# A change to a kernel

A Trainium2 kernel in raw Bass. Each change is traced through the code before it is run; then its result is given, and at the end why.

## The inputs

From the reference program:

~~~python
D_MODEL = 1024
BATCH = 1
SEQ = 512
DEPTH = 1
GMLP_WIDTH = 512
GMLP_GROUPS = 4
GMLP_GROUP_DIM = GMLP_WIDTH // GMLP_GROUPS
CHUNK = 128
ATTN_PATTERNS = ((128, 1), (512, 4), (2048, 16))
N_ATTN_GROUPS = len(ATTN_PATTERNS)
HEADS_PER_GROUP = 4
HEAD_DIM = 128
ATTN_GROUP_WIDTH = HEADS_PER_GROUP * HEAD_DIM
ATTN_WIDTH = N_ATTN_GROUPS * ATTN_GROUP_WIDTH
ROPE_DIM = HEAD_DIM // 4
ROPE_THETA = 500000.0
N_BRANCHES = 2
D_FF = 4 * D_MODEL
D_IN = 2 * GMLP_WIDTH + 3 * ATTN_WIDTH + N_BRANCHES * D_MODEL
NORM_EPS = 1e-6
MASK_VALUE = -1e30
DEPTH_2 = 2
CHUNK_2 = 64
N_MIXERS = 4
N_A = len(range(0, DEPTH_2, N_MIXERS))
N_B = len(range(1, DEPTH_2, N_MIXERS))
N_C = len(range(2, DEPTH_2, N_MIXERS))
N_D = len(range(3, DEPTH_2, N_MIXERS))
EPS = 1e-6
Q_BLOCK = 128
MLA_HEADS = 16
MLA_NOPE = 64
MLA_ROPE = 32
MLA_QK = MLA_NOPE + MLA_ROPE
MLA_V = 64
MLA_Q_RANK = 384
MLA_KV_RANK = 256
ROPE_BASE = 10000.0
ML_HEADS = 4
ML_QK = D_MODEL // 8
ML_V = D_MODEL // 4
def setup_inputs(seed=0):
    out = dict(first_inputs(seed))
    for name, value in second_inputs(seed + 1).items():
        if name != "x":
            out[name + "_2"] = value
    return out
def setup_inputs(seed=0):
    import zlib
    import numpy as np
    out = dict(_drawn_inputs(seed))
    spreads = {}
    factors = {'b_gate': 8.0,
     'ln_v_bias': 4.227,
     'norm_mix_2': 4.472,
     'norm_ffn_2': 3.105,
     'mla_q_norm_2': 8.0,
     'mla_kv_norm_2': 8.0,
     'mla_q_gain_2': 8.0,
     'mla_k_gain_2': 8.0,
     'mlstm_head_norm_2': 8.0}
    for name, (base, spread) in spreads.items():
        noise = np.random.default_rng([zlib.crc32(name.encode()), seed]).standard_normal(out[name].shape)
        drawn = base * np.exp(spread * noise) if base else spread * noise
        out[name] = __import__('jax').numpy.asarray(drawn.astype(out[name].dtype))
    for name, factor in factors.items():
        out[name] = (out[name] * factor).astype(out[name].dtype)
    return out
~~~

## The kernel

This version passes the check below. Parts that the changes do not touch are left out, as marked.

~~~python
from contextlib import ExitStack
import concourse.bass as bass
from concourse import mybir
P = 128
S = 512
D = 1024
NT = S // P
KD = D // P
UC = 2048
GW = 512
NG = 3
NH = 4
# ... lines 13 to 18 left out
LH, LQK, LV = 4, 128, 256
# ... lines 20 to 31 left out
MUL, ADD, SUB, MAXOP, BYP = ALU.mult, ALU.add, ALU.subtract, ALU.max, ALU.bypass
class Count:
    def __init__(self, handle):
        self.sem, self.base = handle, 0
    def at(self, n):
        return self.base + n
    def passed(self, n):
        self.base += n
# ... lines 40 to 49 left out
def mm3(pe, out, ah, al, bh, bl, start, stop):
    pe.matmul(out, ah, bh, start=start, stop=False)
    pe.matmul(out, ah, bl, start=False, stop=False)
    return pe.matmul(out, al, bh, start=False, stop=stop)
def plan_units(A):
# ... lines 55 to 65 left out
    at = {}
# ... lines 67 to 91 left out
        at[name] = len(units)
# ... lines 93 to 95 left out
        at[name] = len(units)
# ... lines 97 to 118 left out
    hq, hv = LH * LQK, LH * LV
    for h in range(LH):
# ... lines 121 to 129 left out
def build(nc, A, out, stop_after=99):
    with ExitStack() as ctx:
        def sb(name, shape, dt=F32):
            return ctx.enter_context(nc.sbuf_tensor(name, shape, dt))
        def count(name):
            return Count(ctx.enter_context(nc.semaphore(name)))
        units, at = plan_units(A)
# ... lines 137 to 143 left out
        RAW = sb("raw_weights", [P, 2, UC])
        WH = sb("weights_hi", [P, 2, UC], F32R)
        WL = sb("weights_lo", [P, 2, UC], F32R)
        NTH = sb("norm_T_hi", [P, KD, S], F32R)
        NTL = sb("norm_T_lo", [P, KD, S], F32R)
        AH = sb("act_T_hi", [P, 8, S], F32R)
        AL = sb("act_T_lo", [P, 8, S], F32R)
        X = sb("residual", [P, NT, D])
        IDENT = sb("ident", [P, P])
        MASK = sb("masks", [P, NG, MW], BF16)
        CM = sb("chunk_masks", [P, 2, S])
        COLS = sb("gain_columns", [P, 10, KD])
# ... lines 156 to 163 stand in the diff
        NACOL = SM[:, 416:432].rearrange("p (t h) -> p t h", t=NT)
        PS = ctx.enter_context(nc.psum_tensor("psum", [P, 8, 512], F32))
        (C_PRE, C_MLP, C_N0, C_F0, C_N1, C_F1, C_HEAD, C_GATE) = range(8)
        C_MISC, NCOL = 9, 9 * KD + QR // P + KVR // P
        def col(which, k):
            return COLS[:, which, k:k + 1]
# ... lines 170 to 175 left out
        stage_ld = count("stage_params_landed")
        c_cast = count("masks_cast")
# ... lines 178 to 182 left out
        tp = count("transposed")
        th = count("T_hi_made")
        tl = count("T_lo_made")
        ev = count("psum_evacuated")
        v1 = count("vector_step")
# ... lines 188 to 205 left out
        a1 = count("act_step")
        bcd = count("rows_broadcast")
        norm_counts = (sq, smk, xn, a1, ms, rt, rs, tp, th, tl)
# ... lines 209 to 217 left out
        def split_hi(act, u):
# ... lines 219 to 222 left out
            act.activation(WH[:, u % 2, 0:c], RAW[:, u % 2, 0:c], ACT.Copy).then_inc(w_hi, 1)
        def split_lo(dve, u):
            dve.wait_ge(w_hi, u + 1)
            c = units[u].cols
            dve.tensor_tensor(WL[:, u % 2, 0:c], RAW[:, u % 2, 0:c],
                              WH[:, u % 2, 0:c].bitcast(F32), SUB).then_inc(w_lo, 1)
# ... lines 229 to 233 left out
        def group_T(pe, u, off, step, kt, bank, srch, srcl, k0=0, width=S, ready=None):
            for k in range(kt):
                if ready:
                    ready(pe, k)
                w = slice(off + k * step, off + k * step + P)
                mm = mm3(pe, PS[:, bank, 0:width], WH[:, u % 2, w], WL[:, u % 2, w],
                         srch[:, k0 + k, :], srcl[:, k0 + k, :], k == 0, k == kt - 1)
            return mm.then_inc(gemm, 1)
        def group_N(pe, u, off, step, n, kt, out_ap, t, srch, srcl, k0=0, ready=None):
            for k in range(kt):
                if ready:
                    ready(pe, k)
                w = slice(off + k * step, off + k * step + n)
                tt = slice(t * P, t * P + P)
                mm = mm3(pe, out_ap, srch[:, k0 + k, tt], srcl[:, k0 + k, tt],
                         WH[:, u % 2, w], WL[:, u % 2, w], k == 0, k == kt - 1)
            return mm.then_inc(gemm, 1)
        def init_stage():
            rows = SCR[:, 4096:4096 + P]
            with nc.Block() as block:
                @block.sync
                def _(sp):
# ... lines 256 to 258 left out
                    sp.wait_ge(stage_ld.sem, 10 * 16)
                    load_unit(sp, 1)
                    sp.dma_start(MRAW, A["c_masks"]).then_inc(c_cast.sem, 16)
                    sp.dma_start(CM[:, :, :], A["c_cm"]).then_inc(c_cast.sem, 16)
                    sp.wait_ge(param.sem, 2 * 16)
                @block.scalar
                def _(act):
                    for row, v in ((8 * C_PRE, A["norm_mix_pre"][0]), (8 * C_MLP, A["norm_mlp_pre"][0]),
# ... lines 267 to 271 left out
                        act.dma_start(rows[row:row + n, :], v.rearrange("(k p) -> k p", p=P)).then_inc(stage_ld.sem, 16)
                    split_hi(act, 0)
                @block.tensor
                def _(pe):
                    pe.wait_ge(stage_ld.sem, 10 * 16)
                    pe.wait_ge(param.sem, 2 * 16)
                    pe.transpose(PS[:, 0, 0:NCOL], rows[0:NCOL, :], IDENT[0:NCOL, 0:NCOL]).then_inc(tp.sem, 1)
                @block.vector
                def _(dve):
                    split_lo(dve, 0)
                    dve.wait_ge(tp.sem, 1)
                    dve.tensor_copy(COLS[:, :, :].rearrange("p a k -> p (a k)")[:, 0:NCOL], PS[:, 0, 0:NCOL]).then_inc(v1.sem, 1)
            param.passed(32)
            stage_ld.passed(10 * 16)
            v1.passed(1); tp.passed(1)
        def norm_steps(which, bank0):
            XN = SCR[:, 0:NT * D].rearrange("p (t d) -> p t d", t=NT)
            ssum, mean, root, rstd = (SM[:, i * NT:i * NT + NT] for i in range(4))
            sq, smk, xn, a1, ms, rt, rs, tp, th, tl = (c.copy() for c in norm_counts)
            for c, n in zip(norm_counts, (2, 2, 2, 2, 1, 1, 1, KD, KD, KD)):
                c.passed(n)
            def bank(k):
                return PS[:, (bank0 + k) % 8, :]
            def norm_act(act):
# ... lines 296 to 301 left out
                for t in (1, 3):
                    act.activation(XN[:, t, :], X[:, t, :], ACT.Copy, scale=rstd[:, t:t + 1]).then_inc(a1.sem, 1)
                for k in range(KD):
                    act.wait_ge(tp.sem, tp.at(k + 1))
                    act.activation(NTH[:, k, :], bank(k), ACT.Copy,
                                   scale=col(which, k)).then_inc(th.sem, 1)
            def norm_dve(dve):
                for t in (2, 3):
                    dve.tensor_tensor_reduce(XN[:, t, :], X[:, t, :], X[:, t, :], 1.0, 0.0, MUL, ADD,
# ... lines 311 to 313 left out
                dve.tensor_scalar(mean, ssum, 1.0 / D, EPS, MUL, ADD).then_inc(ms.sem, 1)
# ... lines 315 to 319 left out
                for k in range(KD):
                    dve.wait_ge(th.sem, th.at(k + 1))
                    dve.scalar_tensor_tensor(NTL[:, k, :], bank(k), col(which, k),
                                             NTH[:, k, :].bitcast(F32), MUL, SUB).then_inc(tl.sem, 1)
            def norm_pe(pe):
                for t in range(NT):
                    if t % 2 == 0:
                        pe.wait_ge(xn.sem, xn.at(t // 2 + 1))
                    else:
                        pe.wait_ge(a1.sem, a1.at(t // 2 + 1))
                    for k in range(KD):
                        mm = pe.transpose(bank(k)[:, t * P:t * P + P], XN[:, t, k * P:k * P + P], IDENT[:, :])
                        if t == NT - 1:
                            mm.then_inc(tp.sem, 1)
# ... lines 334 to 336 left out
        def gmlp():
# ... lines 338 to 350 left out
            with nc.Block() as block:
                @block.sync
                def _(sp):
                    sp.dma_start(LG, A["ln_v_gain"][0:1, :].to_broadcast([P, GW])).then_inc(stage_ld.sem, 16)
                    sp.dma_start(LB, A["ln_v_bias"][0:1, :].to_broadcast([P, GW])).then_inc(stage_ld.sem, 16)
                    sp.dma_start(WS, A["w_spatial"][0].rearrange("g t s -> t g s")).then_inc(stage_ld.sem, 16)
                    sp.dma_start(BS, A["b_spatial"].to_broadcast([P, 4, P])).then_inc(stage_ld.sem, 16)
# ... lines 358 to 360 left out
                def _(pe):
                    norm_pe(pe)
                    for j in range(2):
                        u = u0 + j
                        pe.wait_ge(w_lo, u + 1)
                        for t in range(NT):
                            group_N(pe, u, 0, 256, 256, KD, PS[:, 4 + t, 256 * j:256 * j + 256], t, NTH, NTL,
                                    ready=ready if j == t == 0 else None)
                    for j in range(2):
                        pe.wait_ge(w_lo, u0 + 2 + j + 1)
                        for c in range(2):
                            group_T(pe, u0 + 2 + j, c * P, 256, KD, 2 * j + c, NTH, NTL)
                    pe.wait_ge(stage_ld.sem, stage_ld.at(64))
                    pe.wait_ge(ev.sem, ev.at(4))
                    for g in range(4):
                        mm = pe.transpose(PS[:, 4, g * P:g * P + P], WS[:, g, :], IDENT[:, :])
                    mm.then_inc(tp.sem, 1)
                    pe.wait_ge(v1.sem, v1.at(6))
                    for g in range(4):
# ... lines 380 to 382 left out
                        mm.then_inc(tp.sem, 1)
                @block.scalar
                def _(act):
# ... lines 386 to 388 left out
                    for t in range(NT):
                        act.wait_ge(gemm, g0 + 4 + t + 1)
                        act.activation(VG[:, t, :], PS[:, 4 + t, :], ACT.Gelu_apprx_tanh).then_inc(ev.sem, 1)
                    split_hi(act, u0 + 3)
                    for g in range(4):
# ... lines 394 to 397 left out
                        act.activation(UT[:, g, :], PS[:, g, :], ACT.Gelu_apprx_tanh).then_inc(ev.sem, 1)
                    split_hi(act, u0 + 4)
                    for g in range(4):
                        act.wait_ge(xn.sem, xn.at(g + 1))
                        act.activation(AH[:, g, :], TMP[:, g, :], ACT.Copy).then_inc(th.sem, 1)
                @block.vector
                def _(dve):
# ... lines 405 to 407 left out
                    for t in range(NT):
                        dve.wait_ge(ev.sem, ev.at(t + 1))
# ... lines 410 to 415 left out
                    dve.tensor_scalar(ve, mv[:, :, 1], EPS, None, ADD).then_inc(v1.sem, 1)
                    split_lo(dve, u0 + 3)
                    dve.wait_ge(c_cast.sem, c_cast.at(32))
# ... lines 419 to 422 left out
                    for t in range(NT):
                        mm = dve.tensor_scalar(VG[:, t, :], VG[:, t, :], mv[:, t, 0:1], rstd[:, t:t + 1], SUB, MUL)
                    mm.then_inc(v1.sem, 1)
                    dve.wait_ge(v1.sem, v1.at(4))
                    dve.wait_ge(stage_ld.sem, stage_ld.at(64))
                    dve.tensor_tensor(VG, VG, LG.unsqueeze(1).to_broadcast([P, NT, GW]), MUL).then_inc(v1.sem, 1)
                    dve.wait_ge(tp.sem, tp.at(1))
# ... lines 430 to 432 left out
                    dve.tensor_tensor(VG, VG, LB.unsqueeze(1).to_broadcast([P, NT, GW]), ADD).then_inc(v1.sem, 1)
                    split_lo(dve, u0 + 4)
                    for g in range(4):
                        dve.wait_ge(tp.sem, tp.at(g + 2))
                        dve.wait_ge(ev.sem, ev.at(4 + g + 1))
                        v = PS[:, (5, 6, 7, 4)[g], :].rearrange("p (c t) -> p c t", c=NT)
                        dve.tensor_tensor(TMP[:, g, :].rearrange("p (c t) -> p c t", c=NT), v,
                                          BS[:, g, :].unsqueeze(1).to_broadcast([P, NT, P]), ADD).then_inc(a1.sem, 1)
                        dve.wait_ge(a1.sem, a1.at(g + 1))
                        dve.tensor_tensor(TMP[:, g, :], TMP[:, g, :], UT[:, g, :], MUL).then_inc(xn.sem, 1)
                    for g in range(4):
                        dve.wait_ge(th.sem, th.at(g + 1))
                        dve.tensor_tensor(AL[:, g, :], TMP[:, g, :], AH[:, g, :].bitcast(F32), SUB).then_inc(tl.sem, 1)
            smk.passed(1); c_cast.passed(32)
            stage_ld.passed(64); ev.passed(8); tp.passed(5); v1.passed(6); rt.passed(1)
            ms.passed(4); xn.passed(4); th.passed(4); tl.passed(4); bcd.passed(1); a1.passed(4)
        def dilated():
# ... lines 450 to 471 left out
            with nc.Block() as block:
                @block.sync
                def _(sp):
                    sp.dma_start(COS, A["c_cos1"]).then_inc(stage_ld.sem, 16)
                    sp.dma_start(SIN, A["c_sin1"]).then_inc(stage_ld.sem, 16)
# ... lines 477 to 479 left out
                def _(pe):
                    def fill(h, f):
# ... lines 482 to 485 left out
                        if n >= 2:
                            pe.wait_ge(ev.sem, ev.at(n - 1))
# ... lines 488 to 518 left out
                    def values(h, t):
                        i, js = NT * h + t, tiles(t)
                        if t == 0:
                            pe.wait_ge(ev.sem, ev.at(NFILL * (h + 1)))
# ... lines 523 to 539 left out
                    for h in range(NH):
                        more = h + 1 < NH
                        for t in range(NT):
# ... lines 543 to 545 left out
                            else:
                                pe.wait_ge(w_lo, ug + t // 2 + 1)
                                pe.wait_ge(ev.sem, ev.at(NFILL * NH + t - 1))
# ... lines 549 to 559 left out
                def _(act):
                    def evac(h, f):
# ... lines 562 to 566 left out
                        if f < 6:
                            act.activation(QK[:, h % 2, f // 2, f % 2, :], bank, ACT.Copy).then_inc(ev.sem, 1)
                        elif f < 8:
                            act.activation(VN[:, h % 2, 2 * (f - 6):2 * (f - 6) + 2, 0:256],
                                           bank.rearrange("p (t e) -> p t e", t=2), ACT.Copy).then_inc(ev.sem, 1)
                        else:
                            act.activation(VN[:, h % 2, :, 256:384], bank.rearrange("p (t e) -> p t e", t=NT),
                                           ACT.Copy).then_inc(ev.sem, 1)
                    def store(h):
                        act.wait_ge(otd.sem, otd.at(h + 1))
                        act.activation(AH[:, 4 + h, :], PS[:, 6, :], ACT.Copy).then_inc(th.sem, 1)
                    for f in range(NFILL):
                        evac(0, f)
                    for h in range(NH):
                        more = h + 1 < NH
                        for t in range(NT):
# ... lines 583 to 590 left out
                            for b in (0, 2):
                                act.wait_ge(ptr.sem, ptr.at(3 * i + b + 1))
                                w = min(512, m - 512 * b)
                                act.activation(PT[:, 512 * b:512 * b + w], PS[:, 2 + b, 0:w], ACT.Copy).then_inc(pte.sem, 1)
# ... lines 595 to 597 left out
                            else:
# ... lines 599 to 601 left out
                                act.activation(GATE[:, t, :], PS[:, (NFILL * NH + t) % 2, :], ACT.Copy).then_inc(ev.sem, 1)
                    store(NH - 1)
                @block.vector
                def _(dve):
                    def behind(h, f):
# ... lines 607 to 613 left out
                        dve.wait_ge(ev.sem, ev.at(NFILL * h + f + 1))
# ... lines 615 to 619 left out
                        dve.tensor_tensor(z, z, R1, ADD).then_inc(ropes.sem, 1)
                        dve.wait_ge(ropes.sem, ropes.at(r + 1))
                    def store(h):
                        dve.wait_ge(th.sem, th.at(h + 1))
                        dve.tensor_tensor(AL[:, 4 + h, :], PS[:, 6, :], AH[:, 4 + h, :].bitcast(F32), SUB).then_inc(tl.sem, 1)
                    dve.wait_ge(stage_ld.sem, stage_ld.at(32))
                    for f in range(NFILL):
                        behind(0, f)
                    for h in range(NH):
                        more = h + 1 < NH
                        for t in range(NT):
# ... lines 631 to 633 left out
                            for g in range(NG):
# ... lines 635 to 637 left out
                                dve.tensor_tensor_reduce(SB[:, o:o + w], PS[:, 2 + g, 0:w], MASK[:, g, m0:m0 + w],
                                                         1.0, -3.0e38, ADD, MAXOP, mx[:, g:g + 1]).then_inc(smk.sem, 1)
                                o += w
                            dve.wait_ge(smk.sem, smk.at(NG * (i + 1)))
                            dve.tensor_reduce(mall, mx, AX.X, MAXOP).then_inc(a1.sem, 1)
                            dve.wait_ge(a1.sem, a1.at(i + 1))
# ... lines 644 to 665 left out
        def gates():
# ... lines 667 to 669 left out
            with nc.Block() as block:
# ... lines 671 to 675 left out
                def _(pe):
                    n = 4
                    for j in range(2):
                        for q in range(0 if j else 2, 4):
                            u = u0 + 6 * j + q
                            pe.wait_ge(w_lo, u + 1)
                            for c in range(2):
                                if n >= 8:
                                    pe.wait_ge(ev.sem, ev.at(n - 8 + 1 if n - 8 < 8 else 8))
                                group_T(pe, u, c * P, 256, KD, n % 8, NTH, NTL)
                                n += 1
                        for b in range(2):
                            u = u0 + 6 * j + 4 + b
                            pe.wait_ge(w_lo, u + 1)
                            for c in range(4):
                                pe.wait_ge(ev.sem, ev.at(8 * j + 4 * b + c + 1))
# ... lines 692 to 813 left out
        def ffn(which, name, up, down, gain, last=False):
# ... lines 815 to 824 left out
            with nc.Block() as block:
# ... lines 826 to 874 left out
                def hi(act, i, d):
# ... lines 876 to 878 left out
                    act.activation(WH[:, u % 2, :], RAW[:, u % 2, :], ACT.Copy).then_inc(w_hi, 1)
                @block.scalar
                def _(act):
                    norm_act(act)
                    with act.Fori(0, NF) as i:
                        for d in range(2):
                            hi(act, i, d)
                            for f in (2 * d, 2 * d + 1):
# ... lines 887 to 891 left out
                                act.activation(AH[:, f, :], HS[:, f, :], ACT.Copy).then_inc(fh.sem, 1)
                        for d in range(2, 4):
                            hi(act, i, d)
                def lo(dve, i, d):
                    u = u0 + d + 1
                    dve.wait_ge(w_hi, i * 4 + (u + 1))
                    dve.tensor_tensor(WL[:, u % 2, :], RAW[:, u % 2, :], WH[:, u % 2, :].bitcast(F32),
                                      SUB).then_inc(w_lo, 1)
                @block.vector
                def _(dve):
# ... lines 902 to 905 left out
                    with dve.Fori(0, NF) as i:
                        for d in range(2):
                            lo(dve, i, d)
                            for f in (2 * d, 2 * d + 1):
                                dve.wait_ge(fh.sem, i * 4 + fh.at(f + 1))
                                dve.tensor_tensor(AL[:, f, :], HS[:, f, :], AH[:, f, :].bitcast(F32), SUB).then_inc(fl.sem, 1)
                        for d in range(2):
                            lo(dve, i, 2 + d)
                            for t in range(NT):
                                dve.wait_ge(gemm, i * per_step + (gb + 4 + 4 * d + t + 1))
                                z = ACC[:, t, 512 * d:512 * d + 512]
                                dve.tensor_tensor(z, PS[:, t, :], z, ADD).then_inc(acc_s.sem, 1)
# ... lines 918 to 925 left out
            with nc.Block() as block:
# ... lines 927 to 933 left out
                def _(dve):
                    dve.wait_ge(stage_ld.sem, stage_ld.at(16))
# ... lines 936 to 938 left out
                    dve.tensor_scalar(mean, ssum, 1.0 / D, EPS, MUL, ADD).then_inc(ms.sem, 1)
# ... lines 940 to 943 left out
                    for t in range(NT):
                        dve.scalar_tensor_tensor(X[:, t, :], TMP[:, t, :], rstd[:, t:t + 1], X[:, t, :], MUL, ADD).then_inc(resid.sem, 1)
            resid.passed(NT); stage_ld.passed(16); sq.passed(NT)
            ms.passed(1); rt.passed(1); rs.passed(1); v1.passed(NT)
        def mla_down():
# ... lines 949 to 956 left out
            with nc.Block() as block:
                loads(block, u0, u0 + 3)
                @block.tensor
                def _(pe):
# ... lines 961 to 970 left out
                    for k in range(5):
# ... lines 972 to 978 left out
                        mm.then_inc(tp.sem, 1)
                @block.scalar
                def _(act):
# ... lines 982 to 997 left out
                    for k in range(5):
                        act.wait_ge(tp.sem, tp.at(k + 1))
                        act.activation(AH[:, k, :], PS[:, k, :], ACT.Copy, scale=col(C_MISC, k)).then_inc(th.sem, 1)
                @block.vector
                def _(dve):
# ... lines 1003 to 1006 left out
                    dve.tensor_scalar(mean[:, 0:4], ssum[:, 0:4], 1.0 / QR, EPS, MUL, ADD).then_inc(ms.sem, 1)
# ... lines 1008 to 1015 left out
                    dve.tensor_scalar(mean[:, 4:8], ssum[:, 4:8], 1.0 / KVR, EPS, MUL, ADD).then_inc(ms.sem, 1)
# ... lines 1017 to 1021 left out
                    for k in range(5):
                        dve.wait_ge(th.sem, th.at(k + 1))
                        dve.scalar_tensor_tensor(AL[:, k, :], PS[:, k, :], col(C_MISC, k),
                                                 AH[:, k, :].bitcast(F32), MUL, SUB).then_inc(tl.sem, 1)
            sq.passed(8); ms.passed(2); rt.passed(2); rs.passed(2); xn.passed(12)
            tp.passed(5); th.passed(5); tl.passed(5)
        def mla():
# ... lines 1029 to 1073 left out
            order = fills[0] + fills[1] + heads01
# ... lines 1075 to 1081 left out
            for job in order:
# ... lines 1083 to 1089 left out
            with nc.Block() as block:
                @block.sync
                def _(sp):
                    sp.dma_start(ROPE, A["c_rope2"]).then_inc(stage_ld.sem, 16)
                    for j, name in enumerate(("mla_q_gain_2", "mla_k_gain_2")):
                        sp.dma_start(G[:, j, :], A[name][0:1, MNOPE:MQK].to_broadcast([P, MROPE])).then_inc(stage_ld.sem, 16)
# ... lines 1096 to 1101 left out
                def _(pe):
                    def job(what):
                        m = idx[what]
                        if m >= 2:
                            pe.wait_ge(ev.sem, ev.at(emptied[m - 2]))
                            if order[m - 2][0] == "out":
                                pe.wait_ge(tl.sem, tl.at(order[m - 2][1] + 1))
# ... lines 1109 to 1117 left out
                        elif kind == "tr":
# ... lines 1119 to 1122 left out
                            mm.then_inc(tp.sem, 1)
                        else:
# ... lines 1125 to 1127 left out
                            mm.then_inc(tp.sem, 1)
                    def scores(n):
                        pe.wait_ge(ev.sem, ev.at(emptied[idx[("tr", 1, n)]]))
# ... lines 1131 to 1137 left out
                    def turn(n):
                        pe.wait_ge(pex.sem, pex.at(4 * n + 4))
                        for c in range(3):
                            q = 3 * n + c
                            if c == 0 and n:
                                pe.wait_ge(a1.sem, a1.at(n))
# ... lines 1144 to 1150 left out
                    def values(n):
                        pe.wait_ge(pte.sem, pte.at(2 * n + 2))
                        pe.wait_ge(a1.sem, a1.at(n + 1))
# ... lines 1154 to 1177 left out
                def _(act):
                    def empty(what):
                        m = idx[what]
                        src = PS[:, bank(m), :]
                        if what[0] == "q":
                            g, t = what[1:]
                            act.wait_ge(gemm, gb + 8 * g + t + 1)
                            act.activation(QK[:, g % 2, 0, t, :, :].rearrange("p h e -> p (h e)"), src[:, 0:384], ACT.Copy).then_inc(ev.sem, 1)
                        elif what[0] == "kv":
# ... lines 1187 to 1189 left out
                            act.activation(QK[:, g % 2, 1, t, :, 0:MNOPE], kv[:, :, 0:MNOPE], ACT.Copy).then_inc(ev.sem, 1)
                            act.activation(VN[:, g % 2, t, :, :], kv[:, :, MNOPE:MNOPE + MV], ACT.Copy).then_inc(ev.sem, 1)
                        elif what[0] == "tr":
                            j, h = what[1:]
                            act.wait_ge(tp.sem, tp.at(turned[m]))
                            act.activation((QT, KT)[j][:, h % 2, :], src[0:MQK, :], ACT.Copy, scale=GC[:, j:j + 1]).then_inc(ev.sem, 1)
                        else:
                            act.wait_ge(tp.sem, tp.at(turned[m]))
                            act.activation(NTH[:, what[1], :], src, ACT.Copy).then_inc(ev.sem, 1)
                    def squares(g, j):
# ... lines 1200 to 1204 left out
                        act.wait_ge(ev.sem, ev.at(emptied[idx[("kv" if j else "q", g, NT - 1)]]))
# ... lines 1206 to 1238 left out
                    for n in range(MH):
# ... lines 1240 to 1243 left out
                        for k in (0, 2):
# ... lines 1245 to 1248 left out
                            act.activation(PT[:, 4 * k * P:w * P], PS[:, 3 + (3 * n + k) % 2, 0:(w - 4 * k) * P], ACT.Copy).then_inc(pte.sem, 1)
# ... lines 1250 to 1264 left out
                def _(dve):
                    def shared_rope(g):
                        if g >= 2:
                            dve.wait_ge(tp.sem, tp.at(turned[idx[("tr", 1, 4 * g - 5)]]))
                        dve.tensor_copy(QK[:, g % 2, 1, :, :, MNOPE:MQK], KR.unsqueeze(2).to_broadcast([P, NT, 4, MROPE])).then_inc(xn.sem, 1)
                    def sums(g, j):
                        dve.wait_ge(sq.sem, sq.at(2 * g + j + 1))
                        dve.tensor_reduce(ssum[:, 16 * j:16 * j + 16], SQ.rearrange("p (r e) -> p r e", e=MQK), AX.X, ADD).then_inc(ms.sem, 1)
                    def means(g):
                        dve.wait_ge(ms.sem, ms.at(3 * g + 2))
                        dve.tensor_scalar(mean, ssum, 1.0 / MQK, EPS, MUL, ADD).then_inc(ms.sem, 1)
# ... lines 1276 to 1281 left out
                    def rotate(g):
# ... lines 1283 to 1289 left out
                        for j in range(2):
                            x1, x2 = QK[:, g % 2, j, :, :, 64:80], QK[:, g % 2, j, :, :, 80:96]
                            dve.tensor_tensor(x1, RT[:, 4 * j], RT[:, 4 * j + 1], SUB).then_inc(ropes.sem, 1)
                            dve.tensor_tensor(x2, RT[:, 4 * j + 2], RT[:, 4 * j + 3], ADD).then_inc(ropes.sem, 1)
                    def mask(n):
                        if n:
                            dve.wait_ge(ptr.sem, ptr.at(3 * n))
                        for t in S_AT:
# ... lines 1298 to 1300 left out
                            dve.tensor_tensor_reduce(SB[:, off[t]:off[t] + w], PS[:, b, c:c + w], CM[:, 0, S - w:S], 1.0, -3.0e38,
                                                     ADD, MAXOP, mx[:, t:t + 1]).then_inc(smk.sem, 1)
# ... lines 1303 to 1311 left out
                    def out_lo(pair):
                        m = idx[("out", pair)]
                        dve.wait_ge(ev.sem, ev.at(emptied[m]))
                        dve.tensor_tensor(NTL[:, pair, :], PS[:, bank(m), :], NTH[:, pair, :].bitcast(F32), SUB).then_inc(tl.sem, 1)
# ... lines 1316 to 1319 left out
                    dve.wait_ge(stage_ld.sem, stage_ld.at(48))
# ... lines 1321 to 1334 left out
                    for n in range(MH):
# ... lines 1336 to 1339 left out
                        dve.tensor_copy(PT[:, 4 * P:8 * P], PS[:, 3 + (3 * n + 1) % 2, :]).then_inc(a1.sem, 1)
# ... lines 1341 to 1358 left out
            stage_ld.passed(48); tl.passed(8); ropes.passed(16); tp.passed(turned[-1]); ev.passed(emptied[-1])
            for s in (smk, sc, pex):
                s.passed(4 * MH)
            ptr.passed(3 * MH); pte.passed(2 * MH)
            for s in (a1, ond, pvd, smx, rcp):
                s.passed(MH)
            xn.passed(4); sq.passed(8); ms.passed(12); rt.passed(4); rs.passed(4); v1.passed(9); fs.passed(4); fr.passed(32)
        def mlstm():
            u0 = at["mlstm"]
            gb = groups_total[u0 - 1]
            NTRI = NT * (NT + 1) // 2
            HS = SCR[:, 0:4096].rearrange("p (t e) -> p t e", t=NT)
            OG = SCR[:, 4096:8192].rearrange("p (t e) -> p t e", t=NT)
            QK = SCR[:, 8192:10240].rearrange("p (b j s) -> p b j s", b=2, j=2)
            VN = SCR[:, 10240:12288].rearrange("p (b t e) -> p b t e", b=2, t=NT)
            ZB = SCR[:, 12288:13568]
# ... lines 1375 to 1381 stand in the diff
            S_AT = {3: (2, 0), 2: (3, 0), 0: (3, 3 * P), 1: (4, 0)}
            order = [("f", 0, f) for f in range(6)]
            for h in range(LH):
                order += [("f", h + 1, f) for f in range(2) if h + 1 < LH]
                order += [("out", 2 * h - 2 + i) for i in range(2) if h]
                order += [("f", h + 1, f) for f in range(2, 6) if h + 1 < LH]
            order += [("out", 2 * LH - 2 + i) for i in range(2)]
            idx = {job: m for m, job in enumerate(order)}
            def groups_behind(h, f):
                return gb + 10 * h + (2, 4, 5, 6, 8, 10)[f]
            norm_act, norm_dve, norm_pe, ready = norm_steps(C_N1, 0)
            with nc.Block() as block:
                @block.sync
# ... lines 1395 to 1401 stand in the diff
                @block.tensor
                def _(pe):
                    norm_pe(pe)
                    def job(what):
                        m = idx[what]
                        bank = m % 2
                        if m >= 2:
                            pe.wait_ge(ev.sem, ev.at(m - 1))
                            if order[m - 2][0] == "out":
                                pe.wait_ge(tl.sem, tl.at(order[m - 2][1] + 1))
                        if what[0] == "f":
# ... lines 1413 to 1415 left out
                            if f // 2 == 1:
                                group_T(pe, u, (f % 2) * KD * P, P, KD, bank, NTH, NTL)
                            else:
                                for i in range(2):
                                    group_N(pe, u, 0, LV, LV, KD, PS[:, bank, i * LV:i * LV + LV], 2 * (f % 2) + i, NTH, NTL,
# ... lines 1421 to 1427 left out
                    def scores(h):
                        pe.wait_ge(ev.sem, ev.at(idx[("f", h, 3)] + 1))
# ... lines 1430 to 1447 left out
                    def values(h):
# ... lines 1449 to 1451 left out
                            pe.wait_ge(ond.sem, ond.at(h))
                        for t in range(NT):
                            for j in range(t + 1):
                                mm = pe.matmul(PS[:, 6 + t // 2, (t % 2) * LV:(t % 2) * LV + LV],
                                               PT[:, off[t] + j * P:off[t] + j * P + P], VN[:, h % 2, j, :],
                                               start=j == 0, stop=j == t)
# ... lines 1458 to 1468 stand in the diff
                    for t in range(NT):
                        for c, r in ((0, RNA), (4, RNM)):
                            mm = pe.transpose(PS[:, 6, 8 * t + c:8 * t + c + 4], r[:, t * P:t * P + P], IDENT[0:LH, 0:LH])
                    mm.then_inc(tp.sem, 1)
                    for f in range(3, 6):
                        job(("f", 0, f))
                    pe.wait_ge(v1.sem, v1.at(11))
                    for h in range(LH):
                        more = h + 1 < LH
# ... lines 1478 to 1492 left out
                    for i in range(2):
                        job(("out", 2 * LH - 2 + i))
                @block.scalar
                def _(act):
                    norm_act(act)
                    def empty(what):
                        m = idx[what]
                        bank = PS[:, m % 2, :]
                        if what[0] == "f":
# ... lines 1502 to 1505 left out
                            two = slice(2 * (f % 2), 2 * (f % 2) + 2)
                            pair = bank.rearrange("p (t e) -> p t e", t=2)
                            if f < 2:
                                act.activation(VN[:, h % 2, two, :], pair, ACT.Copy).then_inc(ev.sem, 1)
                            elif f < 4:
                                act.activation(QK[:, h % 2, f - 2, :], bank, ACT.Copy, scale=(1.0, float(LQK) ** -0.5)[f - 2]).then_inc(ev.sem, 1)
                            else:
                                act.activation(OG[:, two, LV * h:LV * h + LV], pair, ACT.Sigmoid).then_inc(ev.sem, 1)
                        else:
                            k = what[1]
# ... lines 1516 to 1522 stand in the diff
                        act.activation(row, row, ACT.Tanh, scale=1.0 / CAP).then_inc(a1.sem, 1)
                    act.wait_ge(a1.sem, a1.at(3))
                    act.activation(LF, LF, ACT.Exp, scale=-CAP).then_inc(a1.sem, 1)
                    act.wait_ge(a1.sem, a1.at(4))
                    act.activation(LF, LF, ACT.Ln, bias=1.0).then_inc(a1.sem, 1)
# ... lines 1528 to 1534 stand in the diff
                    for h in range(LH):
                        more = h + 1 < LH
                        for i, t in enumerate(S_AT):
                            w = (t + 1) * P
                            act.wait_ge(smx.sem, smx.at(4 * h + i + 1))
# ... lines 1540 to 1544 left out
                        for c in (0, 2):
# ... lines 1546 to 1549 left out
                            act.activation(PT[:, 4 * c * P:w * P], PS[:, 2 + c, 0:(w - 4 * c) * P], ACT.Copy).then_inc(pte.sem, 1)
# ... lines 1551 to 1561 left out
                                           accum_out=ssum[:, t:t + 1]).then_inc(sq.sem, 1)
                        act.wait_ge(ms.sem, ms.at(h + 1))
                        act.activation(root, mean, ACT.Sqrt).then_inc(rt.sem, 1)
                        if more:
                            empty(("f", h + 1, 5))
                    for i in range(2):
# ... lines 1568 to 1573 stand in the diff
                    def out_lo(k):
                        m = idx[("out", k)]
# ... lines 1576 to 1592 stand in the diff
                    dve.wait_ge(v1.sem, v1.at(6))
                    dve.tensor_tensor_scan(RNM, RA, RA, 0.0, MAXOP, MAXOP).then_inc(v1.sem, 1)
                    dve.wait_ge(v1.sem, v1.at(7))
                    dve.tensor_scalar(RNA, RNM, -1.0, None, MUL).then_inc(v1.sem, 1)
                    dve.wait_ge(v1.sem, v1.at(8))
                    dve.tensor_tensor(RNM, NB, RNA, ADD).then_inc(v1.sem, 1)
                    dve.tensor_copy(AROW[:, :], RA).then_inc(v1.sem, 1)
                    lo(0, 2)
                    dve.wait_ge(a1.sem, a1.at(6))
                    dve.tensor_copy(NACOL, PS[:, 6, 0:32].rearrange("p (t n) -> p t n", t=NT)[:, :, 0:4]).then_inc(v1.sem, 1)
                    lo(0, 4)
                    for h in range(LH):
                        more = h + 1 < LH
# ... lines 1606 to 1608 left out
                        for t in S_AT:
                            w = (t + 1) * P
                            dve.tensor_tensor(ZB[:, off[t]:off[t] + w], PS[:, 5, 0:w], CM[:, 1, S - w:S], ADD).then_inc(smx.sem, 1)
                        if more:
                            lo(h + 1, 0)
                        for i, t in enumerate(S_AT):
# ... lines 1615 to 1619 left out
                            dve.tensor_tensor_reduce(z, PS[:, b, c:c + w], z, 1.0, 0.0, MUL, ADD, den[:, t:t + 1]).then_inc(smk.sem, 1)
# ... lines 1621 to 1637 left out
                        e = slice(LV * h, LV * h + LV)
# ... lines 1639 to 1643 left out
                        dve.tensor_scalar(mean, ssum, 1.0 / LV, EPS, MUL, ADD).then_inc(ms.sem, 1)
# ... lines 1645 to 1647 left out
                        for t in range(NT):
                            dve.scalar_tensor_tensor(HS[:, t, e], HS[:, t, e], rstd[:, t:t + 1], OG[:, t, e],
                                                     MUL, MUL).then_inc(xn.sem, 1)
                    for i in range(2):
                        out_lo(2 * LH - 2 + i)
            for s in (smk, sc, pex, smx, sq, xn):
# ... lines 1654 to 1660 stand in the diff
                @block.sync
                def _(sp):
                    sp.dma_start(out[0].rearrange("(t p) d -> p t d", p=P), X[:, :, :]).then_inc(stored.sem, 16)
                    sp.wait_ge(stored.sem, stored.at(16))
                    sp.wait_ge(w_ld[0], 16)
                    sp.wait_ge(w_ld[1], 16)
# ... lines 1667 to 1687 left out
def constants():
# ... lines 1689 to 1707 left out
        return (np.arange(S, dtype=np.float32)[:, None] * inv[None, :]).astype(np.float64)
# ... lines 1709 to 1714 left out
    sel = np.zeros((LH, LH, P), np.float32)
    for h in range(LH):
# ... lines 1717 to 1719 left out
_INS = ["x", "norm_mix_pre", "w_in", "b_gate", "ln_v_gain", "ln_v_bias", "w_spatial", "b_spatial",
# ... lines 1721 to 1723 left out
        "mlstm_w_in_2", "mlstm_w_if_2", "mlstm_b_if_2", "mlstm_head_norm_2", "mlstm_w_o_2",
# ... lines 1725 to 1740 left out
    for i, (shape, dtype) in enumerate(_OUTS):
# ... lines 1742 to 1747 left out
~~~

## The check

Each version is built for the chip and then run in the instruction-level simulator with its race detector on. The run must end, and the outputs must be finite and agree with the reference within bounds. A version can fail by a data race, a semaphore race, a deadlock, NaN or inf, wrong values, a read of memory that it has not written, or a refusal by the build. The simulator fills memory that was never written with NaN and refuses most reads of bytes that still belong to an earlier tile.

## Change 1, to the kernel above

~~~diff
--- before.py
+++ after.py
@@ -156,8 +156,8 @@
         SCR = sb("scratch", [P, 16384])
         MRAW = SCR[:, 10240:10240 + NG * MW]
         SM = sb("small", [P, 512])
-        WFH = sb("gate_weights_hi", [P, 64], F32R)
-        WFL = sb("gate_weights_lo", [P, 64], F32R)
+        WFH = sb("gate_weights_hi", [P, KD, 36], F32R)
+        WFL = sb("gate_weights_lo", [P, KD, 36], F32R)
         SEL = SCR[0:LH, 15360:15872].rearrange("p (h n) -> p h n", h=LH)
         AROW = SCR[0:LH, 15872:16384]
         EM = SM[:, 400:416].rearrange("p (t h) -> p t h", t=NT)
@@ -1375,7 +1375,7 @@
             PT = SCR[:, 13568:14848]
             JUNK = SCR[:, 14848:15104]
             WR = SCR[:, 4096:4160].rearrange("p (k n) -> p k n", k=KD)
-            BI = SCR[0:LH, 4160:4162]
+            BI = (SCR[0:LH, 4160:4161], SCR[32:32 + LH, 4160:4161])
             GI, LF, NB, RA, RNA, RNM, ONE = (SCR[0:LH, 512 + 512 * i:1024 + 512 * i] for i in range(7))
             den, dab, dmx, rden, ssum, mean, root, rstd = (SM[:, 200 + 4 * i:204 + 4 * i] for i in range(8))
             off = [t * (t + 1) // 2 * P for t in range(NT)]
@@ -1395,7 +1395,7 @@
                 def _(sp):
                     sp.dma_start(WR, A["mlstm_w_if_2"][0].rearrange("(k p) n -> p k n", p=P)).then_inc(stage_ld.sem, 16)
                     for c in range(2):
-                        sp.dma_start(BI[:, c:c + 1], A["mlstm_b_if_2"][0:1, LH * c:LH * c + LH].rearrange("o n -> n o")).then_inc(stage_ld.sem, 16)
+                        sp.dma_start(BI[c], A["mlstm_b_if_2"][0:1, LH * c:LH * c + LH].rearrange("o n -> n o")).then_inc(stage_ld.sem, 16)
                     sp.dma_start(SEL[:, :, :], A["c_sel"]).then_inc(stage_ld.sem, 16)
                     for u in range(u0, u0 + 12):
                         load_unit(sp, u + 2)
@@ -1458,11 +1458,9 @@
                         mm.then_inc(pvd.sem, 1)
                     job(("f", 0, 0))
                     pe.wait_ge(v1.sem, v1.at(1))
-                    for c in range(2):
-                        for k in range(KD):
-                            w = slice(8 * k + 4 * c, 8 * k + 4 * c + 4)
-                            mm = mm3(pe, PS[0:LH, 2 + c, :], WFH[:, w], WFL[:, w], NTH[:, k, :], NTL[:, k, :], k == 0, k == KD - 1)
-                        mm.then_inc(tp.sem, 1)
+                    for k in range(KD):
+                        mm = mm3(pe, PS[0:36, 2, :], WFH[:, k, :], WFL[:, k, :], NTH[:, k, :], NTL[:, k, :], k == 0, k == KD - 1)
+                    mm.then_inc(tp.sem, 1)
                     job(("f", 0, 1))
                     job(("f", 0, 2))
                     pe.wait_ge(v1.sem, v1.at(9))
@@ -1516,7 +1514,10 @@
                             act.wait_ge(otd.sem, otd.at(k + 1))
                             act.activation(AH[:, k, :], bank, ACT.Copy, scale=col(C_HEAD, k)).then_inc(ev.sem, 1)
                     act.wait_ge(stage_ld.sem, stage_ld.at(64))
-                    act.activation(WFH[:, :], SCR[:, 4096:4160], ACT.Copy).then_inc(a1.sem, 1)
+                    act.wait_ge(c_cast.sem, c_cast.at(2))
+                    for c in range(2):
+                        mm = act.activation(WFH[:, :, 32 * c:32 * c + LH], WR[:, :, LH * c:LH * c + LH], ACT.Copy)
+                    mm.then_inc(a1.sem, 1)
                     empty(("f", 0, 0))
                     for c, row in enumerate((GI, LF)):
                         act.wait_ge(v1.sem, v1.at(2 + c))
@@ -1528,7 +1529,7 @@
                     empty(("f", 0, 1))
                     empty(("f", 0, 2))
                     empty(("f", 0, 3))
-                    act.wait_ge(tp.sem, tp.at(3))
+                    act.wait_ge(tp.sem, tp.at(2))
                     act.activation(EM, PS[:, 6, 0:32].rearrange("p (t n) -> p t n", t=NT)[:, :, 4:8], ACT.Exp).then_inc(a1.sem, 1)
                     empty(("f", 0, 4))
                     empty(("f", 0, 5))
@@ -1568,6 +1569,9 @@
                         empty(("out", 2 * LH - 2 + i))
                 @block.vector
                 def _(dve):
+                    dve.memset(WFH[:, :, :].bitcast(F32), 0.0)
+                    dve.memset(WFL[:, :, :].bitcast(F32), 0.0).then_inc(c_cast.sem, 1)
+                    dve.memset(ONE, 1.0).then_inc(c_cast.sem, 1)
                     norm_dve(dve)
                     def lo(h, f):
                         split_lo(dve, u0 + 3 * h + f // 2 + 1)
@@ -1576,17 +1580,20 @@
                         dve.wait_ge(ev.sem, ev.at(m + 1))
                         dve.scalar_tensor_tensor(AL[:, k, :], PS[:, m % 2, :], col(C_HEAD, k), AH[:, k, :].bitcast(F32),
                                                  MUL, SUB).then_inc(tl.sem, 1)
-                    dve.memset(ONE, 1.0).then_inc(c_cast.sem, 1)
                     dve.wait_ge(a1.sem, a1.at(1))
-                    dve.tensor_tensor(WFL[:, :], SCR[:, 4096:4160], WFH[:, :].bitcast(F32), SUB).then_inc(v1.sem, 1)
+                    for c in range(2):
+                        mm = dve.tensor_tensor(WFL[:, :, 32 * c:32 * c + LH], WR[:, :, LH * c:LH * c + LH],
+                                               WFH[:, :, 32 * c:32 * c + LH].bitcast(F32), SUB)
+                    mm.then_inc(v1.sem, 1)
                     lo(0, 0)
                     for c, row in enumerate((GI, LF)):
-                        dve.wait_ge(tp.sem, tp.at(c + 1))
-                        dve.tensor_scalar(row, PS[0:LH, 2 + c, :], BI[:, c:c + 1], None, ADD).then_inc(v1.sem, 1)
+                        if c == 0:
+                            dve.wait_ge(tp.sem, tp.at(1))
+                        dve.tensor_scalar(row, PS[32 * c:32 * c + LH, 2, :], BI[c], None, ADD).then_inc(v1.sem, 1)
                     dve.wait_ge(a1.sem, a1.at(2))
                     dve.tensor_scalar(GI, GI, CAP, None, MUL).then_inc(v1.sem, 1)
                     dve.wait_ge(a1.sem, a1.at(5))
-                    dve.wait_ge(c_cast.sem, c_cast.at(1))
+                    dve.wait_ge(c_cast.sem, c_cast.at(2))
                     dve.tensor_tensor_scan(NB, ONE, LF, 0.0, MUL, ADD).then_inc(v1.sem, 1)
                     dve.wait_ge(v1.sem, v1.at(5))
                     dve.tensor_tensor(RA, GI, NB, ADD).then_inc(v1.sem, 1)
@@ -1654,7 +1661,7 @@
                 s.passed(4 * LH)
             for s in (ond, pvd, rcp, bcd, ms, rt, rs, fr):
                 s.passed(LH)
-            stage_ld.passed(64); a1.passed(6); v1.passed(11); c_cast.passed(1); tp.passed(3); ev.passed(len(order))
+            stage_ld.passed(64); a1.passed(6); v1.passed(11); c_cast.passed(2); tp.passed(2); ev.passed(len(order))
             otd.passed(2 * LH); tl.passed(2 * LH); ptr.passed(3 * LH); pte.passed(2 * LH); fs.passed(2 * LH)
         def store_now():
             with nc.Block() as block:
~~~

### Trace

1. The hunks in order.
   - Allocation: WFH and WFL go from [P, 64] to [P, 8, 36], F32R.
   - BI: the pair of columns 4160:4162 on partitions 0-3 becomes two [4, 1] slices at column 4160, on partitions 0-3 and 32-35.
   - sync: each bias DMA targets `BI[c]`.
   - tensor: two chains into banks 2 and 3 become one chain into `PS[0:36, 2, :]`, with one `tp` increment instead of two.
   - scalar: a wait on `c_cast.at(2)`, two copies into WFH, and the EM wait moves from `tp.at(3)` to `tp.at(2)`.
   - vector, start: memsets of WFH, WFL and ONE stand before `norm_dve(dve)`, with two `c_cast` increments.
   - vector, later: the old ONE memset goes, WFL is made in two pieces, GI and LF are read from bank 2, and the scan waits for `c_cast.at(2)`.
   - totals: `c_cast.passed(2)`, `tp.passed(2)`.

2. Space. Each weight buffer was 64*4 = 256 bytes per partition and is now 8*36*4 = 1152. Together they grow by 1792 bytes. The left-out value of `MW`, the width of the masks, prevents a total, so no refusal can be shown from this.

3. Could the padded weight columns be unwritten? The memsets cover all 36 columns of every k. The copies fill 0:4 and 32:36 from WR columns 0:4 and 4:8. Columns 4:32 stay zero, so output rows 4-31 are zero and are never read. The ACT copies follow `c_cast.at(2)`. Increment 1 comes from the WFL memset, behind the WFH memset on the strict FIFO VectorE queue, and increment 2 from ONE. DVE writes WFL only after `a1.at(1)`, which ACT gives after its wait. This is covered.

4. Do the matmul operands agree? For k = 0, `WFH[:, 0, :]` is 128 by 36, the moving operand is 128 by 512, and the output is 36 partitions by 512 fp32 columns, one bank. Start is true only in the first of 24 matmuls (k = 0), stop only in the last (k = 7). The Trainium skill's PSUM page says the first matmul clears written bits over the bank and the quadrants it writes; 36 rows touch quadrants 0 and 1, and every row is written by every matmul of this chain. Accumulation is sound. The PE waits `v1.at(1)`, which comes from the second WFL piece.

5. Are the gate rows and biases right? c = 0 reads PSUM partitions 0:4 with `BI[0]`; c = 1 reads 32:36 with `BI[1]`, whose DMA wrote partitions 32-35. Both inputs start at the same partition and the output starts at 0. ACT waits `stage_ld.at(64)` before its first weight copy, and DVE follows through `a1.at(1)`, so the four 16-count loads have landed. The input starts are quadrant-aligned, and each instruction has one tensor input plus one pointer scalar. The page's hang clause needs two SBUF tensor inputs, so it does not apply.

6. Do the `tp` counts close? The gate chain gives 1, the RNA/RNM transposes give 2. DVE waits for 1 at c = 0 and needs no second wait for c = 1, since both halves come from the same finished chain. ACT waits for 2 before EM. `tp.passed(2)` matches. The norm's own eight were passed by `norm_steps`. The `v1` sequence remains 1 for WFL, 2 and 3 for GI and LF, 4 for the CAP multiply, 5 for the scan. No lost increment.

7. Who owns ONE's bytes from the new memset until the scan? The view is item i = 6 of `SCR[0:LH, 512 + 512 * i:1024 + 512 * i]`, hence SCR columns 3584:4096 on partitions 0-3. `norm_steps` declares `XN = SCR[:, 0:NT * D]`, hence columns 0:4096. XN[:, 3, :] is 3072:4096 and contains every byte of ONE.

8. Does the norm write that part after the memset? In vector program order the sequence is the three memsets, then `norm_dve(dve)`. Its printed loop `for t in (2, 3)` issues `tensor_tensor_reduce(XN[:, t, :], X[:, t, :], X[:, t, :], ...)`; t = 2 covers 2048:3072, t = 3 covers 3072:4096. The squares replace ONE. Then ACT's `for t in (1, 3)` writes `XN[:, 3, :]` as X times rstd, over the same columns. The PE transposes need that value and NTH/NTL are correct. Before the change, the memset stood after `norm_dve`, whose last waits on `th` follow the transposes, so it came after all XN traffic.

9. Is ONE refilled before its use? The old `dve.memset(ONE, 1.0)` is deleted, and none of the printed later lines assigns ONE. The scan waits `a1.at(5)` and `c_cast.at(2)`; the latter only remembers the early memset. It therefore multiplies by normalised residual values of row 384 + p, features 512 to 1023, for p = 0 to 3, in place of 1.0.

10. What does the scan give? `tensor_tensor_scan(NB, ONE, LF, 0.0, MUL, ADD)` should form NB[s] = NB[s-1] + LF[s]. At s = 0 the initial zero hides the fault and NB[0] = LF[0]. At s = 1 it is x*LF[0] + LF[1], at s = 256 a product of arbitrary signed factors of order one has replaced the sum, and at s = 511 the same. The cumulative forget gate is lost; RA, RNM, AROW and EM inherit it, so the decay weights of every head change.

11. Could this be non-finite or a race first? Typical factors have RMS one, so NB stays moderate. RNM = NB - runmax(0, GI + NB), which is at most -GI, and GI is capped, so EM does not overflow. Values stay finite. For ordering, DVE's memset and its t = 3 reduce are on one FIFO engine with another reduce between; ACT's write needs rstd, which depends on those sums. A same-engine overwrite without a wait could conceivably be reported, but the Trainium skill's demonstrated stale case is read-after-write, so this is the smaller possibility.

12. Weighed: the padded weights, bank 2 packing and counters close. The clobbered ONE happens on every schedule, since program order itself places the norm after the memset. The forecast is finite but wrong outputs, with a report on the overlapping writes as the lesser alternative.

Verdict before the run: it gives wrong values (chance of passing: 3 in 100).

### Result

The version failed with a data race.

~~~text
RaceCondition: Single-core race (core 0)
WRITE(scratch) without proper synchronization with prior op WRITE(scratch) which is DVE instruction #1010, but this WRITE is only synchronized with DVE instructions through #1007.
Prior Instruction I-10231 : DVE Memset out=[dt.float32@scratch_set+3584:[[16384, 4], [1, 512]]] mode=Const constant=1065353216  update:S[masks_cast]++1
Current Instruction I-10233 : DVE TENSOR_TENSOR_REDUCE out=[dt.float32@scratch_set+3072:[[16384, 128], [1, 1024]], dt.float32@small_set+3:[[512, 128], [1, 1]]] in=[dt.float32@residual_set+3072:[[4096, 128], [1, 1024]], dt.float32@residual_set+3072:[[4096, 128], [1, 1024]], 0, 1] isa_opcode=174 verify=True op_name=TENSOR_TENSOR_REDUCE rd1_en=True subdim=0 shape=CustomDveShape.TTSS imm2=0.0 row=1 perf_max=0 stateful=False 
~~~

## Trying a fix

Step 8 found the overwrite, with steps 7 and 9: I-10231 is the memset of `ONE` at `scratch` 3584, #1010; I-10233 is the t = 3 reduce from 3072, synchronised only through #1007. The fill must follow `norm_dve(dve)` but precede the `a1.at(1)` wait, since ACT awaits `c_cast.at(2)`.

~~~diff
--- before.py
+++ after.py
@@ -1572,5 +1572,4 @@
                     dve.memset(WFH[:, :, :].bitcast(F32), 0.0)
                     dve.memset(WFL[:, :, :].bitcast(F32), 0.0).then_inc(c_cast.sem, 1)
-                    dve.memset(ONE, 1.0).then_inc(c_cast.sem, 1)
                     norm_dve(dve)
                     def lo(h, f):
@@ -1581,4 +1580,5 @@
                         dve.scalar_tensor_tensor(AL[:, k, :], PS[:, m % 2, :], col(C_HEAD, k), AH[:, k, :].bitcast(F32),
                                                  MUL, SUB).then_inc(tl.sem, 1)
+                    dve.memset(ONE, 1.0).then_inc(c_cast.sem, 1)
                     dve.wait_ge(a1.sem, a1.at(1))
                     for c in range(2):
~~~

The last `th` wait of `norm_dve` follows every transpose of XN, so the moved memset meets no pending access and `ONE` keeps 1.0 until the scan. Both `c_cast` increments stay on VectorE, and none of its waits before the second needs the ACT copies, so no cycle arises. The remaining risk is a fault hidden so far, in the strided weight copies or the operands on partitions 32 to 35; it looks small. Chance of passing: 88 in 100.

The patched version passed the check.

The run confirms that `ONE`, filled between `norm_dve(dve)` and the `a1.at(1)` wait, passes with the packed gate chain intact; the patched version was not run on a chip. The patch cures the fault. It gives up the early fill, and ACT's two weight copies, which need only the first `c_cast` increment, still wait through `c_cast.at(2)` for a fill they never read.

## Why change 1 failed

The rule that decides the case is the message's: a VectorE write over an earlier VectorE write needs synchronisation, queue order aside. Before the change the memset of `ONE` stood behind the last `th` waits of `norm_dve`, so it came after all XN traffic.

A chip would be harmed too (not run). The Trainium skill's PSUM page calls the VectorE queue strict FIFO, and in that order the norm destroys the ones, so the scan multiplies by normalised residual data.

The trace in hindsight. Step 11 went wrong. It set the pair aside with "DVE's memset and its t = 3 reduce are on one FIFO engine with another reduce between", and took a measured read-after-write case as if it limited what the race detector reports. Queue order was not enough for the detector: no printed wait consumes the memset's `c_cast` increment before the reduce, and the detector meets the reduce long before any output is compared.

Steps 7 and 8 found the right bytes and the right two instructions. Step 12 then ranked the late consequence above the earlier report. The wrong values it named follow from the code, but no run got as far as comparing them, and in the patched version `ONE` is filled after the norm. Step 11's "NB stays moderate" was also an assumption: no printed line bounds products of residual values.

To carry over. When a memset is moved across a helper that reuses the same scratch, compute both column ranges, then look for a wait, direct or through another engine, or an explicit drain, that puts the memset's completion before the overlapping write. Check as well that the filled value is still there at its use: a wait alone would order the two writes here and still leave the ones overwritten. If there is no such wait or drain, and no barrier between the two, expect the race detector to report it even on one VectorE queue, before any wrong value is compared.
